# A change to a kernel

A Trainium2 kernel in Tile for eight cores. Each change is traced through the code before it is run; then its result is given, and at the end why.

## The inputs

From the reference program:

~~~python
D_MODEL = 1024
BATCH = 1
SEQ = 2048
DEPTH = 2
CHUNK = 64
HEAD_DIM = 64
ROPE_THETA = 10000.0
EPS = 1e-6
NEG_INF = -1e30
A_Q_HEADS = 8
A_KV_HEADS = 2
A_WINDOW = 128
A_WIN_CHUNKS = A_WINDOW // CHUNK
B_HEADS = 8
B_PREV_CHUNKS = 8
B_MAX_REL = 128
C_HEADS = 8
C_V_DIM = 2 * HEAD_DIM
Q_BLOCK = 128
A_Q = A_Q_HEADS * HEAD_DIM
A_KV = A_KV_HEADS * HEAD_DIM
A_W = A_Q
B_W = B_HEADS * HEAD_DIM
EVEN_IN = A_Q + 2 * A_KV + A_W + 4 * B_W
EVEN_MIX = A_W + B_W
C_QK = C_HEADS * 2 * HEAD_DIM
C_W = C_HEADS * C_V_DIM
ODD_IN = 2 * C_QK + 2 * C_W
N_EVEN = (DEPTH + 1) // 2
N_ODD = DEPTH // 2
EVEN_SIZES = (A_Q, A_KV, A_KV, A_W, B_W, B_W, B_W, B_W)
kernel_name = "chunk_causal_hybrid_swa_relbias_diffattn"
_drawn_inputs = setup_float32
def setup_float32(seed: int = 0) -> dict:
    key = jax.random.key(0)
    ks = jax.random.split(key, 24)
    f32 = jnp.float32
    def gain(k, shape):
        return jnp.ones(shape, f32) + 0.02 * jax.random.normal(k, shape, f32)
    return {
        "x": jax.random.normal(ks[0], (BATCH, SEQ, D_MODEL), f32),
        "ev_norm": gain(ks[1], (N_EVEN, D_MODEL)),
        "ev_w_in": jax.random.normal(ks[2], (N_EVEN, D_MODEL, EVEN_IN), f32) * D_MODEL ** -0.5,
        "ev_w_out": jax.random.normal(ks[3], (N_EVEN, EVEN_MIX, D_MODEL), f32) * EVEN_MIX ** -0.5,
        "ev_a_q_norm": gain(ks[4], (N_EVEN, HEAD_DIM)),
        "ev_a_k_norm": gain(ks[5], (N_EVEN, HEAD_DIM)),
        "ev_a_sinks": jax.random.normal(ks[6], (N_EVEN, A_Q_HEADS), f32),
        "ev_b_q_norm": gain(ks[7], (N_EVEN, HEAD_DIM)),
        "ev_b_k_norm": gain(ks[8], (N_EVEN, HEAD_DIM)),
        "ev_b_rel_bias": 0.5 * jax.random.normal(ks[9], (N_EVEN, B_HEADS, 2 * B_MAX_REL + 1), f32),
        "od_norm": gain(ks[10], (N_ODD, D_MODEL)),
        "od_w_in": jax.random.normal(ks[11], (N_ODD, D_MODEL, ODD_IN), f32) * D_MODEL ** -0.5,
        "od_w_out": jax.random.normal(ks[12], (N_ODD, C_W, D_MODEL), f32) * C_W ** -0.5,
        "od_q_norm": gain(ks[13], (N_ODD, HEAD_DIM)),
        "od_k_norm": gain(ks[14], (N_ODD, HEAD_DIM)),
        "od_lambda_q1": 0.1 * jax.random.normal(ks[15], (N_ODD, HEAD_DIM), f32),
        "od_lambda_k1": 0.1 * jax.random.normal(ks[16], (N_ODD, HEAD_DIM), f32),
        "od_lambda_q2": 0.1 * jax.random.normal(ks[17], (N_ODD, HEAD_DIM), f32),
        "od_lambda_k2": 0.1 * jax.random.normal(ks[18], (N_ODD, HEAD_DIM), f32),
        "od_subln": gain(ks[19], (N_ODD, C_V_DIM)),
    }
def setup_float32(seed=0):
    import zlib
    import numpy as np
    out = dict(_drawn_inputs(seed))
    spreads = {}
    factors = {'ev_norm': 8.0,
     'ev_a_q_norm': 8.0,
     'ev_a_k_norm': 8.0,
     'ev_a_sinks': 8.0,
     'ev_b_q_norm': 8.0,
     'ev_b_k_norm': 8.0,
     'ev_b_rel_bias': 2.875,
     'od_norm': 3.695,
     'od_q_norm': 7.012,
     'od_k_norm': 7.223,
     'od_lambda_q1': 2.692,
     'od_lambda_k1': 3.707,
     'od_lambda_q2': 2.876,
     'od_lambda_k2': 5.849,
     'od_subln': 8.0}
    for name, (base, spread) in spreads.items():
        noise = np.random.default_rng([zlib.crc32(name.encode()), seed]).standard_normal(out[name].shape)
        drawn = base * np.exp(spread * noise) if base else spread * noise
        out[name] = __import__('jax').numpy.asarray(drawn.astype(out[name].dtype))
    for name, factor in factors.items():
        out[name] = (out[name] * factor).astype(out[name].dtype)
    return out
def setup_inputs():
    return {k: jnp.asarray(v).astype(jnp.bfloat16) for k, v in setup_float32(0).items()}
~~~

## The kernel

This version passes the check below.

~~~python
import math
import numpy as np
import concourse.bass as bass
import concourse.tile as tile
from concourse import mybir
from concourse.masks import make_identity
F32 = mybir.dt.float32
F16 = mybir.dt.float16
BF16 = mybir.dt.bfloat16
ACT = mybir.ActivationFunctionType
ALU = mybir.AluOpType
AX = mybir.AxisListType
S, D, P, NT = 2048, 1024, 128, 16
EPS = 1e-6
BIG = 60000.0
GROUPS = [list(range(8))]
EVEN_OFF = dict(aq=0, ak=512, av=640, ag=768, bq=1280, bk=1792, bv=2304, bg=2816)
def input_shard_spec():
    eight = ("core_a", "core_b", "hbm")
    return {
        "ev_a_sinks": (None, eight),
        "ev_b_rel_bias": (None, eight, None),
    }
def _tables():
    inv = 1.0 / (10000.0 ** (np.arange(0, 64, 2, dtype=np.float32) / np.float32(64)))
    ang = np.arange(S, dtype=np.float32)[:, None] * inv[None, :].astype(np.float32)
    cos, sin = np.cos(ang).astype(np.float32), np.sin(ang).astype(np.float32)
    tok = lambda a: np.ascontiguousarray(a.reshape(NT, P, 32).transpose(1, 0, 2))
    ch = np.arange(S) // 64
    oh16 = (ch[None, :] % 16 == np.arange(16)[:, None]).astype(np.float32)
    oh32 = (ch[None, :] == np.arange(32)[:, None]).astype(np.float32)
    qa = np.zeros((16, S), np.float32)
    qb = np.zeros((32, S), np.float32)
    for t in range(NT):
        for cq in (2 * t, 2 * t + 1):
            cols = slice(cq * 64, cq * 64 + 64)
            okA = {(cq - j) % 16 for j in range(3)}
            okB = {(cq - j) % 16 for j in range(9)}
            for j in range(16):
                qa[j, cols] = 0.0 if j in okA else -BIG
                qb[j, cols] = 0.0 if j in okB else -BIG
            for c in range(2 * t - 8, 2 * t - 2):
                qb[16 + c % 16, cols] = 1.0
    qc = np.where(np.arange(32)[:, None] <= ch[None, :], 0.0, -BIG).astype(np.float32)
    auxA = np.stack([qa, oh16 * BIG], 1)
    auxB = np.stack([qb, np.concatenate([oh16 * BIG, oh16], 0)], 1)
    auxC = np.concatenate([np.stack([qc, oh32 * BIG], 1), np.zeros((32, 2, S), np.float32)], 0)
    return tok(cos), tok(sin), auxA.astype(np.float16), auxB.astype(np.float16), auxC.astype(np.float16)
def kernel(tc, ins, outs):
    nc = tc.nc
    out = outs[0]
    cos_np, sin_np, auxA_np, auxB_np, auxC_np = _tables()
    cos_d = nc.inline_tensor(cos_np, name="cos_tab")
    sin_d = nc.inline_tensor(sin_np, name="sin_tab")
    auxA_d = nc.inline_tensor(auxA_np, name="aux_a")
    auxB_d = nc.inline_tensor(auxB_np, name="aux_b")
    auxC_d = nc.inline_tensor(auxC_np, name="aux_c")
    lam_init = 0.8 - 0.6 * math.exp(-0.3)
    V, A, G, PE = nc.vector, nc.scalar, nc.gpsimd, nc.tensor
    pid = nc.partition_id()
    from contextlib import ExitStack
    with ExitStack() as es:
        es.enter_context(nc.allow_non_contiguous_dma(reason="small gathers"))
        es.enter_context(nc.allow_low_precision(reason="fp16 operands"))
        cst = es.enter_context(tc.tile_pool(name="cst", bufs=1))
        wk = es.enter_context(tc.tile_pool(name="wk", bufs=3))
        sm = es.enter_context(tc.tile_pool(name="sm", bufs=6))
        l1s = ExitStack()
        l1p = l1s.enter_context(tc.tile_pool(name="l1p", bufs=1))
        xo = cst.tile([P, 2, D], BF16, name="xo")
        mhalf = cst.tile([P, 4], F32, name="mhalf")
        V.memset(mhalf[:], -0.5)
        warm = cst.tile([P, 1], F32, name="warm")
        A.activation(warm[:], mhalf[:, 0:1], ACT.Exp)
        g1 = cst.tile([P, D], BF16, name="g1", tag="gd")
        nc.sync.dma_start(out=xo[:, 0, :], in_=ins["x"][0, bass.ds(pid * 128, 128), :])
        A.dma_start(out=g1[:], in_=ins["ev_norm"][0].partition_broadcast(P))
        nc.sync.dma_start(out=xo[:, 1, :], in_=ins["x"][0, bass.ds(pid * 128 + 1024, 128), :])
        def bload(ap1d, n, name, q=G):
            t = cst.tile([P, n], BF16, name=name)
            q.dma_start(out=t[:], in_=ap1d.partition_broadcast(P))
            return t
        gaq = bload(ins["ev_a_q_norm"][0], 64, "gaq")
        gak = bload(ins["ev_a_k_norm"][0], 64, "gak")
        gbq = bload(ins["ev_b_q_norm"][0], 64, "gbq")
        gbk = bload(ins["ev_b_k_norm"][0], 64, "gbk")
        gq2 = bload(ins["od_q_norm"][0], 64, "gq2")
        gk2 = bload(ins["od_k_norm"][0], 64, "gk2")
        cosT = cst.tile([P, NT, 32], F32, name="cosT", tag="yr0")
        sinT = cst.tile([P, NT, 32], F32, name="sinT", tag="yr1")
        nc.sync.dma_start(out=cosT[:], in_=cos_d[:])
        nc.sync.dma_start(out=sinT[:], in_=sin_d[:])
        w1 = cst.tile([P, 8, 512], BF16, name="w1")
        w1v = ins["ev_w_in"][0].rearrange("(k p) n -> p k n", p=P)
        kvh = (pid // 4) * 64
        hq = pid * 64
        secs = [("aq", hq), ("bq", hq), ("ak", kvh), ("bk", hq), ("av", kvh), ("bv", hq), ("ag", hq), ("bg", hq)]
        for j, (nm, off) in enumerate(secs):
            nc.sync.dma_start(out=w1[:, :, j * 64:(j + 1) * 64], in_=w1v[:, :, bass.ds(off + EVEN_OFF[nm], 64)])
        idb = cst.tile([P, P], BF16, name="idb")
        make_identity(nc, idb[:])
        idh = cst.tile([P, P], F16, name="idh")
        V.tensor_copy(idh[:], idb[:])
        Q1 = cst.tile([P, 2, S], F16, name="Q1")
        Q2 = cst.tile([P, 2, S], F16, name="Q2")
        hT = [cst.tile([P, 1024], F16, name=f"hT{h}") for h in range(2)]
        yT = [cst.tile([P, 8, 128], F16, name=f"yT{h}") for h in range(2)]
        x2 = cst.tile([P, 2, D], F32, name="x2")
        def rms_scale(dst, ssq, inv_n, eps, n):
            t = sm.tile([P, n], F32, name="rms_t", tag=f"rms{n}")
            V.tensor_scalar(t[:], ssq, inv_n, eps, ALU.mult, ALU.add)
            G.tensor_tensor(dst, t[:], mhalf[:, 0:n], ALU.pow)
        def a2a(src, dst):
            with tc.collective(replica_groups=GROUPS, shared_outs=[dst[:]], sems=1) as cc:
                (recv,) = cc.sems
                inc = cc.remote_dma_broadcast_einops(dst[:], src[:], remote_sem=recv, rearrange="R p S c -> S p R c")
                cc.wait_inc(recv, inc, acquire=[dst[:]])
        def gather(src, dst):
            with tc.collective(replica_groups=GROUPS, shared_outs=[dst[:]], sems=1) as cc:
                (recv,) = cc.sems
                inc = cc.remote_dma_broadcast_einops(dst[:], src[:], remote_sem=recv, repeat="R p f -> S p R f")
                cc.wait_inc(recv, inc, acquire=[dst[:]])
        pst = ExitStack()
        ps_ = pst.enter_context(tc.tile_pool(name="ps1", bufs=1, space=bass.MemoryType.PSUM))
        class PS:
            def tile(self, shape, dt, name=None, tag=None):
                tag = tag or name
                return ps_.tile(shape, dt, name=name, tag=tag, bufs={"pj": 2, "S": 2}.get(tag, 1))
        ps = PS()
        hn = {}
        def norm(src, gain, h):
            h16 = wk.tile([P, D], F16, name="h16", bufs=1)
            ss = sm.tile([P, 1], F32, name="ss2")
            A.activation(h16[:], src, ACT.Square, accum_out=ss[:])
            rs = sm.tile([P, 1], F32, name="rs2")
            rms_scale(rs[:], ss[:], 1.0 / D, EPS, 1)
            V.scalar_tensor_tensor(h16[:], src, rs[:], gain[:], ALU.mult, ALU.mult)
            hn[h] = h16
        def norm_a(src, h):
            h16 = wk.tile([P, D], F16, name="h16", bufs=1)
            ss = sm.tile([P, 1], F32, name="ss2")
            A.activation(h16[:], src, ACT.Square, accum_out=ss[:])
            rs = sm.tile([P, 1], F32, name="rs2")
            rms_scale(rs[:], ss[:], 1.0 / D, EPS, 1)
            hn[h] = (h16, rs)
        def norm_b(src, gain, h):
            h16, rs = hn[h]
            V.scalar_tensor_tensor(h16[:], src, rs[:], gain[:], ALU.mult, ALU.mult)
            hn[h] = h16
        def spread(h, dst):
            h16 = hn[h]
            th = ps.tile([P, 8, P], F16, name="thp", tag="pt")
            for k in range(8):
                PE.transpose(th[:, k, :], h16[:, k * P:(k + 1) * P], idh[:])
            A.copy(hT[h][:], th[:].rearrange("p k c -> p (k c)"))
            gather(hT[h], dst)
        hA1 = [cst.tile([P, 8, 1024], F16, name=f"hB{h}", tag=f"xh{h}") for h in range(2)]
        for h in range(2):
            norm(xo[:, h, :], g1, h)
            spread(h, hA1[h])
        QKa = l1p.tile([P, 2, S], F16, name="QKa")
        QKb = l1p.tile([P, 2, S], F16, name="QKb")
        V.memset(QKa[64:128], 0.0)
        V.memset(QKb[0:64], 0.0)
        nc.sync.dma_start(out=QKa[64:80], in_=auxA_d[:])
        nc.sync.dma_start(out=QKb[0:32], in_=auxB_d[:])
        rel = ins["ev_b_rel_bias"]
        T = nc.dram_tensor("rel_ext", [1, 384], BF16)
        r1 = rel[0, 0:1, :]
        nc.sync.dma_start(out=T[0:1, 0:256], in_=r1[:, 1:257])
        nc.sync.dma_start(out=T[0, 256:383].unsqueeze(1), in_=r1[0, 256:257].partition_broadcast(127))
        biasn = l1p.tile([P, 256], BF16, name="biasn")
        hk = wk.tile([P, 256], BF16, name="hk", tag="th", bufs=2)
        nc.sync.dma_start(out=hk[:], in_=bass.AP(T[:].tensor, 0, [[1, P], [1, 256]]))
        V.tensor_copy(biasn[:], hk[:, ::-1])
        cfb = cst.tile([P, 1], BF16, name="cfb")
        V.memset(cfb[:], 1.0)
        nc.sync.dma_start(out=cfb[16:32], in_=r1[0, 256:257].partition_broadcast(16))
        V.tensor_scalar(QKb[0:32, 0, :], QKb[0:32, 0, :], cfb[0:32], None, ALU.mult)
        sinkb = cst.tile([P, 1], BF16, name="sinkb")
        nc.sync.dma_start(out=sinkb[:], in_=ins["ev_a_sinks"][0].partition_broadcast(P))
        sink = cst.tile([P, 1], F32, name="sink")
        V.tensor_copy(sink[:], sinkb[:])
        nsk = cst.tile([P, 2], F32, name="nsk")
        V.memset(nsk[:], 3.0e38)
        V.tensor_scalar(nsk[:, 0:1], sinkb[:], -1.0, None, ALU.mult)
        def rope_tables(gq, gk, nm, pool):
            g = cst.tile([P, 2, 64], F32, name="gt" + nm)
            gn = cst.tile([P, 2, 64], F32, name="gn" + nm)
            V.tensor_scalar(g[:, 0, :], gq[:], 0.125, None, ALU.mult)
            V.tensor_copy(g[:, 1, :], gk[:])
            V.tensor_scalar(gn[:, :, 0:32], g[:, :, 32:64], -1.0, None, ALU.mult)
            V.tensor_copy(gn[:, :, 32:64], g[:, :, 0:32])
            c = pool.tile([P, NT, 2, 64], F32, name="C" + nm)
            s = pool.tile([P, NT, 2, 64], F32, name="Sn" + nm)
            for j in range(2):
                for tab, gg, dst in ((cosT, g, c), (sinT, gn, s)):
                    V.tensor_tensor(
                        dst[:, :, j, :].rearrange("p t (h d) -> p t h d", h=2),
                        tab[:].unsqueeze(2).to_broadcast([P, NT, 2, 32]),
                        gg[:, j, :].rearrange("p (h d) -> p h d", h=2).unsqueeze(1).to_broadcast([P, NT, 2, 32]),
                        ALU.mult)
            return c, s
        C1, S1 = rope_tables(gaq, gak, "1", l1p)
        gb = cst.tile([P, 2, 64], F32, name="gb")
        V.tensor_scalar(gb[:, 0, :], gbq[:], 0.125, None, ALU.mult)
        V.tensor_copy(gb[:, 1, :], gbk[:])
        w2 = cst.tile([P, 8, 512], BF16, name="w2")
        w2v = ins["od_w_in"][0].rearrange("(k p) n -> p k n", p=P)
        for j in range(4):
            nc.sync.dma_start(out=w2[:, :, j * 128:(j + 1) * 128], in_=w2v[:, :, bass.ds(pid * 128 + j * 1024, 128)])
        wo1 = cst.tile([P, 8, D], BF16, name="wo1", tag="wo")
        nc.sync.dma_start(out=wo1[0:64], in_=ins["ev_w_out"][0, 0:512, :].rearrange("(r p) n -> p r n", p=64))
        nc.sync.dma_start(out=wo1[64:128], in_=ins["ev_w_out"][0, 512:1024, :].rearrange("(r p) n -> p r n", p=64))
        g2 = cst.tile([P, D], BF16, name="g2", tag="gd")
        nc.sync.dma_start(out=g2[:], in_=ins["od_norm"][0].partition_broadcast(P))
        sub = bload(ins["od_subln"][0], 128, "sub", nc.sync)
        nc.sync.dma_start(out=Q1[64:128], in_=auxC_d[:])
        nc.sync.dma_start(out=Q2[0:64], in_=auxC_d[:])
        subs = cst.tile([P, 128], F32, name="subs")
        V.tensor_scalar(subs[:], sub[:], 0.5 * (1.0 - lam_init), None, ALU.mult)
        lqs = [bload(ins["od_lambda_" + n][0], 64, "l" + n, nc.sync) for n in ("q1", "k1", "q2", "k2")]
        lsum = cst.tile([P, 2], F32, name="lsum")
        ltmp = cst.tile([P, 64], F32, name="ltmp")
        for j in range(2):
            V.tensor_tensor(ltmp[:], lqs[2 * j][:], lqs[2 * j + 1][:], ALU.mult)
            V.tensor_reduce(lsum[:, j:j + 1], ltmp[:], AX.X, ALU.add)
        lexp = cst.tile([P, 2], F32, name="lexp")
        A.activation(lexp[:], lsum[:], ACT.Exp)
        nlam = cst.tile([P, 1], F32, name="nlam")
        V.tensor_tensor(nlam[:], lexp[:, 1:2], lexp[:, 0:1], ALU.subtract)
        V.tensor_scalar(nlam[:], nlam[:], -lam_init, None, ALU.add)
        yr = [cst.tile([P, 8, 128], F16, name=f"yr{h}", tag=f"yr{h}") for h in range(2)]
        V1 = l1p.tile([P, NT, 128], F16, name="V1")
        V2 = cst.tile([P, NT, 128], F16, name="V2")
        SG = cst.tile([P, NT, 128], F16, name="SG")
        hA = [cst.tile([P, 8, 1024], F16, name=f"hA{h}", tag=f"xh{h}") for h in range(2)]
        def qk_norm(pj, eps):
            sq = wk.tile([P, 256], F32, name="sq", bufs=2)
            A.activation(sq[:], pj[:, 0:256], ACT.Square)
            ss = sm.tile([P, 4], F32, name="ss")
            V.tensor_reduce(ss[:], sq[:].rearrange("p (g d) -> p g d", g=4), AX.X, ALU.add)
            rs = sm.tile([P, 4], F32, name="rs")
            rms_scale(rs[:], ss[:], 1.0 / 64, eps, 4)
            qn = wk.tile([P, 4, 64], F32, name="qn", bufs=2)
            V.tensor_tensor(qn[:], pj[:, 0:256].rearrange("p (g d) -> p g d", g=4),
                            rs[:].unsqueeze(2).to_broadcast([P, 4, 64]), ALU.mult)
            return qn
        def put_qk(ps, qk16, dlo, dhi, t):
            tq = ps.tile([P, 2, P], F16, name="tq", tag="x")
            for j in range(2):
                PE.transpose(tq[:, j, :], qk16[:, j * 128:(j + 1) * 128], idh[:])
            c = slice(t * P, (t + 1) * P)
            V.tensor_copy(dlo[0:64, :, c], tq[0:64])
            A.copy(dhi[64:128, :, c], tq[64:128])
        st = {}
        rt2 = []
        dr = {}
        def live(t):
            return 0 <= t < NT
        def project1(t, ks):
            if not live(t):
                return
            if ks[0] == 0:
                st[t] = dict(pj=ps.tile([P, 512], F32, name="pj"))
            pj = st[t]["pj"]
            for k in ks:
                PE.matmul(pj[:], hA1[t // 8][:, t % 8, k * P:(k + 1) * P], w1[:, k, :], start=(k == 0), stop=(k == 7))
        def squares1(t):
            if not live(t):
                return
            d = st[t]
            d["sq"] = wk.tile([P, 256], F32, name="sq", bufs=2)
            A.activation(d["sq"][:], d["pj"][:, 0:256], ACT.Square)
        def gates1(t):
            if not live(t):
                return
            d = st[t]
            A.activation(V1[:, t, :], d["pj"][:, 256:384], ACT.Copy, scale=0.5)
            d["th"] = wk.tile([P, 128], F32, name="th", bufs=2)
            A.activation(d["th"][:], d["pj"][:, 384:512], ACT.Tanh, scale=0.5)
            ss = sm.tile([P, 4], F32, name="ss")
            V.tensor_reduce(ss[:], d["sq"][:].rearrange("p (g d) -> p g d", g=4), AX.X, ALU.add)
            d["rs"] = sm.tile([P, 4], F32, name="rs")
            rms_scale(d["rs"][:], ss[:], 1.0 / 64, EPS, 4)
        def swish1(t):
            if not live(t):
                return
            d = st[t]
            d["sg"] = wk.tile([P, 128], F32, name="sg", bufs=6)
            V.scalar_tensor_tensor(d["sg"][:], d["th"][:], 1.0, d["pj"][:, 384:512], ALU.add, ALU.mult)
        def rotate1(t):
            if not live(t):
                return
            d = st[t]
            qn = wk.tile([P, 4, 64], F32, name="qn", bufs=2)
            V.tensor_tensor(qn[:], d["pj"][:, 0:256].rearrange("p (g d) -> p g d", g=4),
                            d["rs"][:].unsqueeze(2).to_broadcast([P, 4, 64]), ALU.mult)
            qk16 = wk.tile([P, 2, 2, 64], F16, name="qk16")
            q4 = qn[:].rearrange("p (a b) d -> p a b d", a=2)
            G.tensor_tensor(qk16[:, :, 1, :], q4[:, :, 1, :], gb[:], ALU.mult)
            t1 = wk.tile([P, 2, 64], F32, name="t1", bufs=2)
            t2 = wk.tile([P, 2, 64], F32, name="t2", bufs=2)
            G.tensor_tensor(t1[:], q4[:, :, 0, :], C1[:, t], ALU.mult)
            for h in range(2):
                G.tensor_tensor(t2[:, :, h * 32:h * 32 + 32], q4[:, :, 0, 32 - h * 32:64 - h * 32],
                                S1[:, t, :, h * 32:h * 32 + 32], ALU.mult)
            G.tensor_tensor(qk16[:, :, 0, :], t1[:], t2[:], ALU.add)
            d["qk"] = qk16
        def turn1(t):
            if live(t):
                put_qk(ps, st[t]["qk"][:].rearrange("p a b d -> p (a b d)"), QKa, QKb, t)
        def geom1(t):
            n0 = max(0, t - 1)
            nn = (t + 1 - n0) * P
            f0 = max(0, t - 4)
            nf = max(0, (t - 1 - f0)) * P
            return n0, nn, f0, nf, 256 - nn, 512 - nn, 512 + nf
        def score1(t):
            if not live(t):
                return
            n0, nn, f0, nf, a0, b0, b1 = geom1(t)
            Sx = ps.tile([P, 1024], F32, name="Sx", tag="S")
            q = slice(t * P, (t + 1) * P)
            PE.matmul(Sx[:, a0:256], QKa[:, 0, q], QKa[:, 1, n0 * P:(t + 1) * P], start=True, stop=True)
            PE.matmul(Sx[:, b0:512], QKb[:, 0, q], QKb[:, 1, n0 * P:(t + 1) * P], start=True, stop=False)
            PE.matmul(Sx[:, b0:512], idb[:], biasn[:, 256 - nn:256], start=False, stop=True)
            if nf:
                PE.matmul(Sx[:, 512:b1], QKb[:, 0, q], QKb[:, 1, f0 * P:f0 * P + nf], start=True, stop=True)
            st[t]["S"] = Sx
        def peaks1(t):
            if not live(t):
                return
            n0, nn, f0, nf, a0, b0, b1 = geom1(t)
            Sx = st[t]["S"]
            nm = sm.tile([P, 2], F32, name="nm")
            V.tensor_reduce(nm[:, 0:1], Sx[:, a0:256], AX.X, ALU.max, negate=True)
            V.tensor_reduce(nm[:, 1:2], Sx[:, b0:b1], AX.X, ALU.max, negate=True)
            V.tensor_tensor(nm[:], nm[:], nsk[:], ALU.min)
            st[t]["nm"] = nm
        def exps1(t):
            if not live(t):
                return
            n0, nn, f0, nf, a0, b0, b1 = geom1(t)
            d = st[t]
            Sx, nm = d["S"], d["nm"]
            d["p"] = p = wk.tile([P, 1024], F16, name="p1", bufs=2)
            d["l"] = l = sm.tile([P, 2], F32, name="l")
            d["es"] = es = sm.tile([P, 1], F32, name="es")
            A.activation(p[:, a0:256], Sx[:, a0:256], ACT.Exp, bias=nm[:, 0:1], accum_out=l[:, 0:1])
            A.activation(p[:, b0:b1], Sx[:, b0:b1], ACT.Exp, bias=nm[:, 1:2], accum_out=l[:, 1:2])
            A.activation(es[:], sink[:], ACT.Exp, bias=nm[:, 0:1])
        def sums1(t):
            if not live(t):
                return
            d = st[t]
            V.tensor_tensor(d["l"][:, 0:1], d["l"][:, 0:1], d["es"][:], ALU.add)
            d["r"] = sm.tile([P, 2], F32, name="r")
            V.reciprocal(d["r"][:], d["l"][:])
        def flip1(t):
            if not live(t):
                return
            n0, nn, f0, nf, a0, b0, b1 = geom1(t)
            d = st[t]
            cols = [a0 + i * P for i in range(nn // P)] + [b0 + i * P for i in range(nn // P)] + [512 + i * P for i in range(nf // P)]
            d["pt"] = ps.tile([P, 8, P], F16, name="pt")
            for i, c in enumerate(cols):
                PE.transpose(d["pt"][:, i, :], d["p"][:, c:c + P], idh[:])
        def land1(t):
            if not live(t):
                return
            n0, nn, f0, nf, a0, b0, b1 = geom1(t)
            n = 2 * (nn // P) + nf // P
            d = st[t]
            d["pts"] = wk.tile([P, 8, P], F16, name="pts", bufs=2)
            A.copy(d["pts"][:, 0:n, :], d["pt"][:, 0:n, :])
        def mix1(t):
            if not live(t):
                return
            n0, nn, f0, nf, a0, b0, b1 = geom1(t)
            d = st[t]
            kts = [n0 + i for i in range(nn // P)] * 2 + [f0 + i for i in range(nf // P)]
            na, n = nn // P, len(kts)
            o = ps.tile([P, 128], F32, name="o", tag="x")
            for i in range(n):
                lo = 0 if i < na else 64
                PE.matmul(o[:, lo:lo + 64], d["pts"][:, i, :], V1[:, kts[i], lo:lo + 64],
                          start=(i == 0 or i == na), stop=(i == na - 1 or i == n - 1))
            d["y"] = y = wk.tile([P, 128], F16, name="y1")
            for j in range(2):
                c = slice(j * 64, j * 64 + 64)
                V.scalar_tensor_tensor(y[:, c], o[:, c], d["r"][:, j:j + 1], d["sg"][:, c], ALU.mult, ALU.mult)
        def tail1(t):
            if not live(t):
                return
            y = st.pop(t)["y"]
            ty = ps.tile([P, P], F16, name="ty", tag="x")
            PE.transpose(ty[:], y[:], idh[:])
            dr[t] = ty
        def drop1(t):
            if live(t):
                V.tensor_copy(yT[t // 8][:, t % 8, :], dr.pop(t)[:])
        pos = {}
        def out1(h, n, tag):
            pos[h, n] = po = ps.tile([P, 512], F32, name="po", tag=tag)
            c = slice(n * 512, (n + 1) * 512)
            for k in range(8):
                PE.matmul(po[:], yr[h][:, k, :], wo1[:, k, c], start=(k == 0), stop=(k == 7))
        def add1(h, n):
            c = slice(n * 512, (n + 1) * 512)
            V.tensor_tensor(x2[:, h, c], pos.pop((h, n))[:], xo[:, h, c], ALU.add)
        def project2(t, ks):
            if not live(t):
                return
            if ks[0] == 0:
                st[t] = dict(pj=ps.tile([P, 512], F32, name="pj", tag=("pj", "S")[t % 2]))
            pj = st[t]["pj"]
            for k in ks:
                PE.matmul(pj[:], hA[t // 8][:, t % 8, k * P:(k + 1) * P], w2[:, k, :], start=(k == 0), stop=(k == 7))
        def gates2(t):
            if not live(t):
                return
            d = st[t]
            A.copy(V2[:, t, :], d["pj"][:, 256:384])
            d["th"] = wk.tile([P, 128], F32, name="th", bufs=2)
            A.activation(d["th"][:], d["pj"][:, 384:512], ACT.Tanh, scale=0.5)
            ss = sm.tile([P, 4], F32, name="ss")
            V.tensor_reduce(ss[:], d["sq"][:].rearrange("p (g d) -> p g d", g=4), AX.X, ALU.add)
            d["rs"] = sm.tile([P, 4], F32, name="rs")
            rms_scale(d["rs"][:], ss[:], 1.0 / 64, EPS, 4)
            sg = wk.tile([P, 128], F32, name="sg", bufs=6)
            V.scalar_tensor_tensor(sg[:], d["th"][:], 1.0, d["pj"][:, 384:512], ALU.add, ALU.mult)
            V.tensor_tensor(SG[:, t, :], sg[:], subs[:], ALU.mult)
        def rotate2(t):
            if not live(t):
                return
            C2, S2 = rt2
            d = st[t]
            qn = wk.tile([P, 4, 64], F32, name="qn", bufs=2)
            V.tensor_tensor(qn[:], d["pj"][:, 0:256].rearrange("p (g d) -> p g d", g=4),
                            d["rs"][:].unsqueeze(2).to_broadcast([P, 4, 64]), ALU.mult)
            q4 = qn[:].rearrange("p (a b) d -> p a b d", a=2)
            t1 = wk.tile([P, 2, 2, 64], F32, name="u1", tag="t1", bufs=2)
            t2 = wk.tile([P, 2, 2, 64], F32, name="u2", tag="t2", bufs=2)
            bc = lambda a, n: a.unsqueeze(2).to_broadcast([P, 2, 2, n])
            for hh, E in ((0, G), (1, V)):
                E.tensor_tensor(t2[:, :, :, hh * 32:hh * 32 + 32], q4[:, :, :, 32 - hh * 32:64 - hh * 32],
                                bc(S2[:, t, :, hh * 32:hh * 32 + 32], 32), ALU.mult)
            V.tensor_tensor(t1[:], q4, bc(C2[:, t], 64), ALU.mult)
            qk16 = wk.tile([P, 256], F16, name="qk16b", tag="qk16")
            G.tensor_tensor(qk16[:], t1[:].rearrange("p a b d -> p (a b d)"), t2[:].rearrange("p a b d -> p (a b d)"), ALU.add)
            d["qk"] = qk16
        def turn2(t):
            if live(t):
                put_qk(ps, st.pop(t)["qk"][:], Q1, Q2, t)
        def step1(s):
            land1(s - 5)
            gates1(s - 1)
            project1(s, (0, 1, 2))
            drop1(s - 6)
            sums1(s - 5)
            turn1(s - 2)
            swish1(s - 1)
            if s == 15:
                add1(0, 0)
                add1(0, 1)
            exps1(s - 4)
            if s == 15:
                norm_a(x2[:, 0, :], 0)
            project1(s, (3, 4))
            score1(s - 3)
            rotate1(s - 1)
            if s == 16:
                norm_b(x2[:, 0, :], g2, 0)
                spread(0, hA[0])
            if s == 13:
                a2a(yT[0], yr[0])
            mix1(s - 5)
            peaks1(s - 3)
            project1(s, (5, 6, 7))
            squares1(s)
            flip1(s - 4)
            tail1(s - 5)
            if s == 14:
                out1(0, 0, "S")
                out1(0, 1, "pt")
        rt2.extend(rope_tables(gq2, gk2, "2", cst))
        with tc.manual_schedule(engines={mybir.EngineType.PE, mybir.EngineType.Activation, mybir.EngineType.DVE, mybir.EngineType.Pool}):
            def step2(s_):
                gates2(s_ - 1)
                project2(s_, (0, 1, 2, 3))
                rotate2(s_ - 1)
                project2(s_, (4, 5, 6, 7))
                if live(s_):
                    squares1(s_)
                turn2(s_ - 2)
            LAP = 2
            for s_ in range(NT + 6):
                step1(s_)
                if s_ >= NT + 6 - LAP:
                    step2(s_ - (NT + 6 - LAP))
            a2a(yT[1], yr[1])
            for s_ in range(LAP, NT + 2):
                step2(s_)
                if s_ == LAP:
                    out1(1, 0, "S")
                    out1(1, 1, "pt")
                    add1(1, 0)
                    add1(1, 1)
                    norm_a(x2[:, 1, :], 1)
                    norm_b(x2[:, 1, :], g2, 1)
                if s_ == LAP + 1:
                    spread(1, hA[1])
        l1s.close()
        wo2 = cst.tile([P, 8, D], BF16, name="wo2", tag="wo")
        nc.sync.dma_start(out=wo2[:], in_=ins["od_w_out"][0].rearrange("(r p) n -> p r n", p=P))
        l2p = es.enter_context(tc.tile_pool(name="l2p", bufs=1, reuse_waits="tile"))
        wc = es.enter_context(tc.tile_pool(name="wc", bufs=2, reuse_waits="tile"))
        yT2 = [l2p.tile([P, 8, 128], F16, name=f"zT{h}") for h in range(2)]
        yr2 = [l2p.tile([P, 8, 128], F16, name=f"zr{h}") for h in range(2)]
        fin = [l2p.tile([P, D], BF16, name=f"fin{h}") for h in range(2)]
        pst.close()
        ps2_ = es.enter_context(tc.tile_pool(name="ps2", bufs=1, space=bass.MemoryType.PSUM, reuse_waits="tile"))
        class PS2:
            def tile(self, shape, dt, name=None, tag=None):
                tag = tag or name
                return ps2_.tile(shape, dt, name=name, tag=tag, bufs=2)
        ps = PS2()
        s2 = {}
        flip_eng = [0]
        def unit_list(i):
            n = i + 1
            chunks = [(c, min(n, c + 8)) for c in range(0, n, 8)]
            return [(i, ci, m, k0, k1) for ci, (k0, k1) in enumerate(chunks) for m in range(2)]
        def scores2(u):
            i, ci, m, k0, k1 = u
            if i not in s2:
                s2[i] = dict(nm=sm.tile([P, 2, 2], F32, name="nm2"), l=sm.tile([P, 2, 2], F32, name="l2"), pm={})
            d = s2[i]
            Q = (Q1, Q2)[m]
            w = (k1 - k0) * P
            q = slice(i * P, (i + 1) * P)
            d["S", ci, m] = Sx = ps.tile([P, 1024], F32, name="Sx", tag="S")
            for c0 in range(0, w, 512):
                c1 = min(w, c0 + 512)
                PE.matmul(Sx[:, c0:c1], Q[:, 0, q], Q[:, 1, k0 * P + c0:k0 * P + c1], start=True, stop=True)
        def peaks2(u):
            i, ci, m, k0, k1 = u
            d = s2[i]
            w = (k1 - k0) * P
            V.tensor_reduce(d["nm"][:, m, ci:ci + 1], d["S", ci, m][:, 0:w], AX.X, ALU.max, negate=True)
        def exps2(u):
            i, ci, m, k0, k1 = u
            d = s2[i]
            w = (k1 - k0) * P
            d["pm"][ci, m] = pm = wc.tile([P, 1024], F16, name="pm", bufs=13)
            A.activation(pm[:, 0:w], d.pop(("S", ci, m))[:, 0:w], ACT.Exp, bias=d["nm"][:, m, ci:ci + 1],
                         accum_out=d["l"][:, m, ci:ci + 1])
        def alphas2(i):
            d = s2[i]
            nm = d["nm"]
            if i >= 8:
                mn = sm.tile([P, 2], F32, name="mn")
                V.tensor_tensor(mn[:], nm[:, :, 0], nm[:, :, 1], ALU.min)
                d["al"] = al = sm.tile([P, 2, 2], F32, name="al")
                for m in range(2):
                    A.activation(al[:, m, :], nm[:, m, :], ACT.Exp, scale=-1.0, bias=mn[:, m:m + 1])
        def stats2(i):
            d = s2[i]
            l = d["l"]
            nch = 1 + i // 8
            d["r"] = r = sm.tile([P, 2], F32, name="r2")
            lt = l[:, :, 0]
            d1s = [idh]
            if nch == 2:
                al = d["al"]
                la = sm.tile([P, 2, 2], F32, name="la")
                G.tensor_tensor(la[:], l[:], al[:], ALU.mult)
                ltt = sm.tile([P, 2], F32, name="ltt")
                G.tensor_tensor(ltt[:], la[:, :, 0], la[:, :, 1], ALU.add)
                lt = ltt[:]
                d1s = [wc.tile([P, P], F16, name=f"d1{ci}") for ci in range(2)]
                for ci in range(2):
                    G.tensor_scalar(d1s[ci][:], idh[:], al[:, 0, ci:ci + 1], None, ALU.mult)
            V.reciprocal(r[:], lt)
            be = sm.tile([P, 1], F32, name="be")
            V.scalar_tensor_tensor(be[:], lt[:, 0:1], nlam[:], r[:, 1:2], ALU.mult, ALU.mult)
            d["dg"] = dg = []
            for ci in range(nch):
                d2 = wc.tile([P, P], F16, name=f"d2{ci}")
                if nch == 1:
                    V.tensor_scalar(d2[:], idh[:], be[:], None, ALU.mult)
                else:
                    V.tensor_scalar(d2[:], idh[:], d["al"][:, 1, ci:ci + 1], be[:], ALU.mult, ALU.mult)
                dg.append((d1s[ci], d2))
        def turn_group(i, g0):
            d = s2[i]
            n = i + 1
            g1_ = min(n, g0 + 4)
            at = ps.tile([P, 4, P], F32, name="at")
            ci = g0 // 8
            d1, d2 = d["dg"][ci]
            for k in range(g0, g1_):
                c = slice((k - 8 * ci) * P, (k - 8 * ci + 1) * P)
                PE.matmul(at[:, k - g0, :], d["pm"][ci, 0][:, c], d1[:], start=True, stop=False)
                PE.matmul(at[:, k - g0, :], d["pm"][ci, 1][:, c], d2[:], start=False, stop=True)
            d["at", g0] = at
        def land_group(i, g0):
            d = s2[i]
            w = min(i + 1, g0 + 4) - g0
            ats = wc.tile([P, 4, P], F16, name="ats", bufs=3)
            flip_eng[0] += 1
            eng = V.tensor_copy if flip_eng[0] % 5 == 0 else A.copy
            eng(ats[:, 0:w], d.pop(("at", g0))[:, 0:w])
            d["ats", g0] = ats
        def mix_group(i, g0):
            d = s2[i]
            n = i + 1
            if g0 == 0:
                d["ob"] = ps.tile([P, 256], F32, name="o")
                d["o"] = d["ob"][:, 0:128]
            o, ats = d["o"], d.pop(("ats", g0))
            for k in range(g0, min(n, g0 + 4)):
                PE.matmul(o, ats[:, k - g0, :], V2[:, k, :], start=(k == 0), stop=(k == n - 1))
        def scale2(i):
                d = s2[i]
                r, o = d["r"], d["o"]
                jk = wc.tile([P, 128], F16, name="jk", bufs=1)
                ss = sm.tile([P, 1], F32, name="sso")
                A.activation(jk[:], o, ACT.Square, scale=r[:, 0:1], accum_out=ss[:])
                t = sm.tile([P, 1], F32, name="rst")
                G.tensor_scalar(t[:], ss[:], 1.0 / 128, EPS, ALU.mult, ALU.add)
                rs = sm.tile([P, 1], F32, name="rso")
                G.tensor_tensor(rs[:], t[:], mhalf[:, 0:1], ALU.pow)
                f = sm.tile([P, 1], F32, name="f")
                G.tensor_tensor(f[:], rs[:], r[:, 0:1], ALU.mult)
                d["f"] = f
        def shape2(i):
            d = s2[i]
            d["y"] = y = wc.tile([P, 128], F16, name="y2")
            V.scalar_tensor_tensor(y[:], d["o"], d["f"][:], SG[:, i, :], ALU.mult, ALU.mult)
        def tail2(i):
            d = s2[i]
            d["ty"] = d["ob"][:, 128:192].bitcast(F16)
            PE.transpose(d["ty"], d["y"][:], idh[:])
        def drop2(i):
            V.tensor_copy(yT2[i // 8][:, i % 8, :], s2.pop(i)["ty"])
        fa = [cst.tile([P, 2, 8, 512], BF16, name=f"fa{h}", tag=f"xh{h}") for h in range(2)]
        def out2(h, n):
            po = ps.tile([P, 512], F32, name="po2", tag="at")
            c = slice(n * 512, (n + 1) * 512)
            for k in range(8):
                PE.matmul(po[:], yr2[h][:, k, :], wo2[:, k, c], start=(k == 0), stop=(k == 7))
            V.tensor_tensor(fin[h][:, c], po[:], x2[:, h, c], ALU.add)
        def deliver(h, n):
            c = slice(n * 512, (n + 1) * 512)
            gather(fin[h][:, c], fa[h][:, n])
            ov = out[0, h * 1024:(h + 1) * 1024, c].rearrange("(r p) d -> p r d", p=P)
            nc.sync.dma_start(out=ov, in_=fa[h][:, n])
        order = list(range(8)) + list(range(15, 7, -1))
        units = [u for i in order for u in unit_list(i)]
        NU = len(units)
        plan = {}
        def at_tick(j, kind, f, *a):
            plan.setdefault((j, kind), []).append((f, a))
        def fire(j, kind):
            for f, a in plan.pop((j, kind), []):
                f(*a)
        def arrive(j, i):
            drop2(i)
            if i == 7:
                a2a(yT2[0], yr2[0])
                at_tick(j + 5, "pe", out2, 0, 0)
                at_tick(j + 7, "pe", out2, 0, 1)
                at_tick(j + 9, "pe", deliver, 0, 0)
                at_tick(j + 10, "pe", deliver, 0, 1)
            if i == order[-1]:
                a2a(yT2[1], yr2[1])
                for n in range(2):
                    out2(1, n)
                    deliver(1, n)
        with tc.manual_schedule(engines={mybir.EngineType.PE, mybir.EngineType.Activation, mybir.EngineType.DVE, mybir.EngineType.Pool}):
            groups, pend, done = [], None, None
            scores2(units[0])
            peaks2(units[0])
            j = 0
            while j < NU or groups or pend or plan:
                fire(j, "act")
                if j + 1 < NU:
                    scores2(units[j + 1])
                last = j < NU and (j + 1 == NU or units[j + 1][0] != units[j][0])
                if j < NU:
                    exps2(units[j])
                if last:
                    alphas2(units[j][0])
                if done is not None and done < 8:
                    fire(j, "dve")
                    stats2(done)
                if j + 1 < NU:
                    peaks2(units[j + 1])
                fire(j, "dve")
                if done is not None and done >= 8:
                    stats2(done)
                done = units[j][0] if last else None
                g = None
                if groups and groups[0][0] <= j:
                    g = groups.pop(0)[1:]
                    turn_group(*g)
                    land_group(*g)
                if pend:
                    mix_group(*pend)
                    i = pend[0]
                    if pend[1] + 4 > i:
                        at_tick(j + 1, "act", scale2, i)
                        at_tick(j + 2, "dve", shape2, i)
                        big = int(i >= 8)
                        at_tick(j + 2 + big, "pe", tail2, i)
                        at_tick(j + 3 + big, "dve", arrive, j + 3 + big, i)
                fire(j, "pe")
                pend = g
                if last:
                    groups.extend((j + 2 + units[j][0] // 8, units[j][0], g0) for g0 in range(0, units[j][0] + 1, 4))
                j += 1
~~~

## The check

Each version is built for the chip and then run in the instruction-level simulator with its race detector on. The run must end, and the outputs must be finite and agree with the reference within bounds. A version can fail by a data race, a semaphore race, a deadlock, NaN or inf, wrong values, a read of memory that it has not written, or a refusal by the build. The simulator fills memory that was never written with NaN and refuses most reads of bytes that still belong to an earlier tile. Tile gives a tile its slot at its first write; tiles of one tag take their slots in the order in which the code first writes them, while other ready work may be reordered; a deadlock over slots is found when the kernel is built. The race detector takes semaphore waits and drains, with what follows from them, as order. Queue order serves between TensorE's matmuls and transposes, except in the row-tile case below; on another engine it does not order a compute instruction's write after an earlier compute instruction's read, whatever the distance. It also counts as data races, when nothing orders them, two engines on one PSUM bank and 32-partition quadrant, reads included; two matmuls from different row tiles of one tiling mode into one bank and quadrant; and two Pool instructions in which different Q7 cores both read or both write the same 16 partitions, the cores being counted from each operand's start partition. A wait on an engine's compute instruction covers its earlier compute instructions. Most reads of SBUF or PSUM bytes last written under another tensor's name are refused, padding included.

## Change 1, to the kernel above

~~~diff
--- before.py
+++ after.py
@@ -120,8 +120,7 @@
                 (recv,) = cc.sems
                 inc = cc.remote_dma_broadcast_einops(dst[:], src[:], remote_sem=recv, repeat="R p f -> S p R f")
                 cc.wait_inc(recv, inc, acquire=[dst[:]])
-        pst = ExitStack()
-        ps_ = pst.enter_context(tc.tile_pool(name="ps1", bufs=1, space=bass.MemoryType.PSUM))
+        ps_ = es.enter_context(tc.tile_pool(name="ps1", bufs=1, space=bass.MemoryType.PSUM))
         class PS:
             def tile(self, shape, dt, name=None, tag=None):
                 tag = tag or name
@@ -413,7 +412,7 @@
             if not live(t):
                 return
             if ks[0] == 0:
-                st[t] = dict(pj=ps.tile([P, 512], F32, name="pj", tag=("pj", "S")[t % 2]))
+                st[t] = dict(pj=ps.tile([P, 512], F32, name="pj", tag=("pj", "pj", "pt")[t % 3]))
             pj = st[t]["pj"]
             for k in ks:
                 PE.matmul(pj[:], hA[t // 8][:, t % 8, k * P:(k + 1) * P], w2[:, k, :], start=(k == 0), stop=(k == 7))
@@ -424,13 +423,19 @@
             A.copy(V2[:, t, :], d["pj"][:, 256:384])
             d["th"] = wk.tile([P, 128], F32, name="th", bufs=2)
             A.activation(d["th"][:], d["pj"][:, 384:512], ACT.Tanh, scale=0.5)
+            sg = wk.tile([P, 128], F32, name="sg", bufs=6)
+            V.scalar_tensor_tensor(sg[:], d["th"][:], 1.0, d["pj"][:, 384:512], ALU.add, ALU.mult)
+            V.tensor_tensor(SG[:, t, :], sg[:], subs[:], ALU.mult)
+        def powers2(t):
+            if not live(t):
+                return
+            d = st[t]
+            d["sq"] = wk.tile([P, 256], F32, name="sq", bufs=2)
+            A.activation(d["sq"][:], d["pj"][:, 0:256], ACT.Square)
             ss = sm.tile([P, 4], F32, name="ss")
             V.tensor_reduce(ss[:], d["sq"][:].rearrange("p (g d) -> p g d", g=4), AX.X, ALU.add)
             d["rs"] = sm.tile([P, 4], F32, name="rs")
             rms_scale(d["rs"][:], ss[:], 1.0 / 64, EPS, 4)
-            sg = wk.tile([P, 128], F32, name="sg", bufs=6)
-            V.scalar_tensor_tensor(sg[:], d["th"][:], 1.0, d["pj"][:, 384:512], ALU.add, ALU.mult)
-            V.tensor_tensor(SG[:, t, :], sg[:], subs[:], ALU.mult)
         def rotate2(t):
             if not live(t):
                 return
@@ -487,24 +492,22 @@
         rt2.extend(rope_tables(gq2, gk2, "2", cst))
         with tc.manual_schedule(engines={mybir.EngineType.PE, mybir.EngineType.Activation, mybir.EngineType.DVE, mybir.EngineType.Pool}):
             def step2(s_):
-                gates2(s_ - 1)
-                project2(s_, (0, 1, 2, 3))
+                project2(s_, (0, 1, 2, 3, 4, 5, 6, 7))
+                powers2(s_)
                 rotate2(s_ - 1)
-                project2(s_, (4, 5, 6, 7))
-                if live(s_):
-                    squares1(s_)
                 turn2(s_ - 2)
+                gates2(s_)
             LAP = 2
             for s_ in range(NT + 6):
                 step1(s_)
                 if s_ >= NT + 6 - LAP:
                     step2(s_ - (NT + 6 - LAP))
             a2a(yT[1], yr[1])
-            for s_ in range(LAP, NT + 2):
+            for s_ in range(LAP, NT):
                 step2(s_)
                 if s_ == LAP:
                     out1(1, 0, "S")
-                    out1(1, 1, "pt")
+                    out1(1, 1, "S")
                     add1(1, 0)
                     add1(1, 1)
                     norm_a(x2[:, 1, :], 1)
@@ -519,13 +522,6 @@
         yT2 = [l2p.tile([P, 8, 128], F16, name=f"zT{h}") for h in range(2)]
         yr2 = [l2p.tile([P, 8, 128], F16, name=f"zr{h}") for h in range(2)]
         fin = [l2p.tile([P, D], BF16, name=f"fin{h}") for h in range(2)]
-        pst.close()
-        ps2_ = es.enter_context(tc.tile_pool(name="ps2", bufs=1, space=bass.MemoryType.PSUM, reuse_waits="tile"))
-        class PS2:
-            def tile(self, shape, dt, name=None, tag=None):
-                tag = tag or name
-                return ps2_.tile(shape, dt, name=name, tag=tag, bufs=2)
-        ps = PS2()
         s2 = {}
         flip_eng = [0]
         def unit_list(i):
@@ -584,20 +580,21 @@
                     G.tensor_scalar(d1s[ci][:], idh[:], al[:, 0, ci:ci + 1], None, ALU.mult)
             V.reciprocal(r[:], lt)
             be = sm.tile([P, 1], F32, name="be")
-            V.scalar_tensor_tensor(be[:], lt[:, 0:1], nlam[:], r[:, 1:2], ALU.mult, ALU.mult)
+            G.tensor_tensor(be[:], lt[:, 0:1], r[:, 1:2], ALU.mult)
+            G.tensor_tensor(be[:], be[:], nlam[:], ALU.mult)
             d["dg"] = dg = []
             for ci in range(nch):
                 d2 = wc.tile([P, P], F16, name=f"d2{ci}")
                 if nch == 1:
-                    V.tensor_scalar(d2[:], idh[:], be[:], None, ALU.mult)
+                    G.tensor_scalar(d2[:], idh[:], be[:], None, ALU.mult)
                 else:
-                    V.tensor_scalar(d2[:], idh[:], d["al"][:, 1, ci:ci + 1], be[:], ALU.mult, ALU.mult)
+                    G.tensor_scalar(d2[:], idh[:], d["al"][:, 1, ci:ci + 1], be[:], ALU.mult, ALU.mult)
                 dg.append((d1s[ci], d2))
         def turn_group(i, g0):
             d = s2[i]
             n = i + 1
             g1_ = min(n, g0 + 4)
-            at = ps.tile([P, 4, P], F32, name="at")
+            at = ps.tile([P, 4, P], F32, name="at", tag="pj")
             ci = g0 // 8
             d1, d2 = d["dg"][ci]
             for k in range(g0, g1_):
@@ -610,14 +607,14 @@
             w = min(i + 1, g0 + 4) - g0
             ats = wc.tile([P, 4, P], F16, name="ats", bufs=3)
             flip_eng[0] += 1
-            eng = V.tensor_copy if flip_eng[0] % 5 == 0 else A.copy
+            eng = V.tensor_copy if flip_eng[0] % 5 in (0, 2) else A.copy
             eng(ats[:, 0:w], d.pop(("at", g0))[:, 0:w])
             d["ats", g0] = ats
         def mix_group(i, g0):
             d = s2[i]
             n = i + 1
             if g0 == 0:
-                d["ob"] = ps.tile([P, 256], F32, name="o")
+                d["ob"] = ps.tile([P, 256], F32, name="o", tag=("x", "pt")[i % 2])
                 d["o"] = d["ob"][:, 0:128]
             o, ats = d["o"], d.pop(("ats", g0))
             for k in range(g0, min(n, g0 + 4)):
@@ -647,7 +644,7 @@
             V.tensor_copy(yT2[i // 8][:, i % 8, :], s2.pop(i)["ty"])
         fa = [cst.tile([P, 2, 8, 512], BF16, name=f"fa{h}", tag=f"xh{h}") for h in range(2)]
         def out2(h, n):
-            po = ps.tile([P, 512], F32, name="po2", tag="at")
+            po = ps.tile([P, 512], F32, name="po2", tag="pj")
             c = slice(n * 512, (n + 1) * 512)
             for k in range(8):
                 PE.matmul(po[:], yr2[h][:, k, :], wo2[:, k, c], start=(k == 0), stop=(k == 7))
@@ -681,10 +678,13 @@
                     deliver(1, n)
         with tc.manual_schedule(engines={mybir.EngineType.PE, mybir.EngineType.Activation, mybir.EngineType.DVE, mybir.EngineType.Pool}):
             groups, pend, done = [], None, None
+            step2(NT)
             scores2(units[0])
             peaks2(units[0])
             j = 0
             while j < NU or groups or pend or plan:
+                if j == 1:
+                    step2(NT + 1)
                 fire(j, "act")
                 if j + 1 < NU:
                     scores2(units[j + 1])
@@ -693,13 +693,10 @@
                     exps2(units[j])
                 if last:
                     alphas2(units[j][0])
-                if done is not None and done < 8:
-                    fire(j, "dve")
-                    stats2(done)
                 if j + 1 < NU:
                     peaks2(units[j + 1])
                 fire(j, "dve")
-                if done is not None and done >= 8:
+                if done is not None:
                     stats2(done)
                 done = units[j][0] if last else None
                 g = None
@@ -713,11 +710,11 @@
                     if pend[1] + 4 > i:
                         at_tick(j + 1, "act", scale2, i)
                         at_tick(j + 2, "dve", shape2, i)
-                        big = int(i >= 8)
+                        big = 1
                         at_tick(j + 2 + big, "pe", tail2, i)
                         at_tick(j + 3 + big, "dve", arrive, j + 3 + big, i)
                 fire(j, "pe")
                 pend = g
                 if last:
-                    groups.extend((j + 2 + units[j][0] // 8, units[j][0], g0) for g0 in range(0, units[j][0] + 1, 4))
+                    groups.extend((j + 3, units[j][0], g0) for g0 in range(0, units[j][0] + 1, 4))
                 j += 1
~~~

### Trace

1. The hunks in order.
 - `ps1` is entered on `es` rather than `pst`, so it lives to the end.
 - `project2` takes tags `("pj", "pj", "pt")[t % 3]` instead of `("pj", "S")[t % 2]`.
 - `gates2` loses its square and `rs` part to a new `powers2`; tiles `sq`, `ss`, `rs`.
 - `step2` is reordered: project all k, `powers2(s_)`, `rotate2(s_-1)`, `turn2(s_-2)`, `gates2(s_)`. The loop ends at `NT`, and `out1(1, 1)` moves to tag `S`.
 - `pst.close()`, `ps2` and `PS2` go.
 - In `stats2`, `be` and `d2` move to G.
 - `at` and `po2` take tag `pj`, and `ob` takes `("x", "pt")[i % 2]`. `land_group` sends two in five to V.
 - The tick loop gains `step2(NT)` and `step2(NT + 1)`, has one dve firing place before `stats2`, sets `big = 1`, and sets the group delay to `j + 3`.

2. PSUM space. `bufs={"pj": 2, "S": 2}.get(tag, 1)` gives pj 2 banks, S 2 × 4 KiB = 4 banks, pt 1 and x 1: 8 banks, all of PSUM. `ob` is 1 KiB and `at` 2 KiB, so no slot grows. Before, `ps2` held S 4, at 2 and o 2, also 8. Space closes. The difference to note is that `o` had one tag with 2 slots, and now has two tags with one slot each.

3. `project2` slots. pj holds t = 0, 1, 3, 4, 6, 7, ..., 12, 13, 15, and pt holds 2, 5, 8, 11, 14. Is a slot rewritten before its readers are written? pj t=3 takes the slot of t=0, whose readers are `powers2(0)` and `gates2(0)` in step 0 and `rotate2(0)` in step 1. All precede step 3.
 pt t=2 follows `flip1(15)`, read by `land1(15)` at s=20. `spread(1, hA[1])` at s_=3 takes pt after `rotate2(2)` in step 3. pt t=5 comes after the `hT` copy. The last, t=15 on pj, follows t=12, last read in step 13. These close.

4. `out1(1, 0, "S")` and `out1(1, 1, "S")` take the two S slots of `score1(14)` and `score1(15)`, whose `exps1` reads came by s=19. `add1` empties both in the same trip. `project2` no longer uses S. Closed.

5. `powers2` makes `sq`, `ss` and `rs` at step t, and `rotate2(t)` reads `d["rs"]` at step t+1. `st.pop(t)` is in `turn2(t)` at step t+2, after `gates2(t)` at step t. No key is missing. `sq` has 2 slots and its reduce follows at once.

6. After `l1s.close()`, `step2(16)` runs `rotate2(15)` and `turn2(14)`, and `step2(17)` runs `turn2(15)`. These touch `st`, `wk`, `C2`/`S2` (in `cst`), Q1 and Q2, and nothing in `l1p`. Q columns of t=15 and t=14 are needed by units of i=15 and i=14, which start at j=16 and j=20, after the write at j=1. Closed.

7. G operands in `stats2`: `lt` (`l` or `ltt`), `r`, `nlam`, `idh` and `al` are all SBUF, so the rule in the Trainium skill's "PSUM" page that GpSimd cannot touch PSUM is not met. The in-place `be` multiply works partition by partition, each Q7 core on its own 16, with all operands starting at partition 0. Closed.

8. The one-slot tags x and pt for `ob`. First the tick of each event. For i<8 there are two units, so `last` falls at j = 2i+1, and groups are ready at 2i+4. One group is popped per tick, and `pend = g` puts its mix one tick later. If the last mix is at tick L, then scale2 is at L+1, shape2 at L+2, tail2 at L+3 in "pe" and arrive at L+4 in "dve".
 Within a tick the order is fire act, scores, exps, peaks, fire dve, stats, turn, land, mix, fire pe.

9. First trips. i=0: ready 4, mix at 5, tail2 at 8, `drop2(0)` at 9 in dve. i=2 (tag x again): ready 8, mix at 9, after the dve firing. The slot is free by the written order. i=1: mix 7, drop 11; i=3 (pt): mix 11. That also holds with nothing to spare. i=2: drop at 13; i=4: last unit at j=9, ready 12, first mix at 13. It holds.

10. Middle trip. i=4 has n=5 and so two groups, g0=0 and g0=4, popped at 12 and 13 and mixed at 13 and 14. The test `pend[1] + 4 > i` is 4 > 4, false, for the first and 8 > 4 for the second, so L=14. Then scale2 is at 15, shape2 at 16, `tail2(4)` at 17 in "pe" and `drop2(4)` at 18.
 i=6: last unit at j=13, ready 16. i=5 used pops 14 and 15, so there is no backlog; `turn_group(6, 0)` is at 16 and `mix_group(6, 0)` at 17.

11. Does that mix meet a live slot? At tick 17 the code runs `mix_group(*pend)` before `fire(j, "pe")`. `mix_group(6, 0)` does `d["ob"] = ps.tile([P, 256], F32, name="o", tag=("x", "pt")[i % 2])`, tag x, one slot, and its first matmul is the first write. That slot belongs to `ob(4)`.
 `ob(4)` still has accesses to come: `PE.transpose(d["ty"], d["y"][:], idh[:])`, where `d["ty"]` is `d["ob"][:, 128:192]`, on PE later in the same tick, and `drop2(4)` on V at tick 18.

12. Could PE take the transpose first? The block is `tc.manual_schedule(engines={PE, Activation, DVE, Pool})`, so PE keeps the written order. The matmul of `mix_group(6, 0)` waits for the release of `ob(4)`; the release needs `tail2(4)`, which sits behind that matmul on PE. It is a cycle on one queue, whatever the timing of the other engines.

13. Check against the passing constants. There i=4 was ready at 11, mixed at 12 and 13, tail2 (`big` = 0) at 15 and drop at 16 in dve; i=6 was ready at 15 and mixed at 16, after that dve firing. So the old two-slot rotation fitted by the written order, and the alternating tags give the same reuse distance of two. The new constants shift mixes by one but drops by two, which removes the margin.

14. Other places. i=5 and i=7 on pt: `ob(5)` has L=16, tail2 at 19 and drop at 20, while `mix_group(7, 0)` is at 19. Same fault. i=7 and i=15 on pt: L=20, tail2 at 23, drop 24; i=15 has last unit 19, ready 22, mix 23. Same fault. For pj, each `at` is landed in its own tick, so two slots suffice.

15. Ranking. No race or wrong value was found in steps 2 to 7. The cycle in steps 11 and 12 is certain on every schedule that keeps PE's written order, and is met when slots are assigned at build time. The forecast is a deadlock over the x slot between `mix_group(6, 0)` and `tail2(4)`.

Verdict before the run: it deadlocks (chance of passing: 4 in 100).

### Result

The version deadlocked.

~~~text
concourse.bass_interp.DeadlockException: Deadlock detected!
Tile o_2612 (needed by I-2613, InstMatmult from kernel.py::621) is waiting for a slot of tag 'x' of pool 'ps1' (bufs=1); all of that tag's slots are held by o_2499.
If the tiles on a line above must be live at the same time, raise bufs= for their tag or give some of them another tag.
Core 0, ins I-2614, InstMatmult from kernel.py::621 deadlocked waiting for instruction I-2613, InstMatmult from kernel.py::621 to start in instruction I-2614
Core 0, ins I-2615, InstMatmult from kernel.py::621 deadlocked waiting for instruction I-2614, InstMatmult from kernel.py::621 to start in instruction I-2615
Core 0, ins I-2617, InstMatmult from kernel.py::642 deadlocked waiting for instruction I-2616, InstMatmult from kernel.py::621 to start in instruction I-2617
Core 0, ins I-2619, InstMatmult from kernel.py::542 deadlocked waiting for instruction I-2617, InstMatmult from kernel.py::642 to start in instruction I-2619
Core 0, ins I-2620, InstMatmult from kernel.py::542 deadlocked waiting for instruction I-2619, InstMatmult from kernel.py::542 to start in instruction I-2620
Core 0, ins I-2623, InstTensorReduce from kernel.py::547 deadlocked waiting for instruction I-2620, InstMatmult from kernel.py::542 to complete in instruction I-2623
Core 0, ins I-2623, InstTensorReduce from kernel.py::547 deadlocked waiting for instruction I-2619, InstMatmult from kernel.py::542 to complete in instruction I-2623
Core 0, ins I-2624, InstTensorCopy from kernel.py::644 deadlocked waiting for instruction I-2617, InstMatmult from kernel.py::642 to complete in instruction I-2624
Core 0, ins I-2624, InstTensorCopy from kernel.py::644 deadlocked waiting for instruction I-2623, InstTens
~~~

## Trying a fix

Steps 11 to 14 found it: `o_2612` is `ob(6)`, written first by I-2613; `o_2499` is `ob(4)`. Its transpose I-2617 and copy I-2624 stand behind that matmul. `big = 1` is the line at fault; the drop must precede the next same-tag mix.

~~~diff
--- before.py
+++ after.py
@@ -711,5 +711,5 @@
                         at_tick(j + 1, "act", scale2, i)
                         at_tick(j + 2, "dve", shape2, i)
-                        big = 1
+                        big = int(i >= 8)
                         at_tick(j + 2 + big, "pe", tail2, i)
                         at_tick(j + 3 + big, "dve", arrive, j + 3 + big, i)
~~~

Tail2 for i<8 moves to L+2 and the drop to L+3. Drops of 4, 5 and 7 fall at 17, 19 and 23, before mixes of 6, 7 and 15 in those same ticks. From 15 down, drops such as 30, 34, 38 and 42 precede mixes 31, 35, 39 and 43. No slot or space is added; `pm` and `d2` still rotate in time. The risk is a later fault that the build stop hid. Chance of passing: 87 in 100.

The patched version passed the check.

The run confirms that `big = int(i >= 8)` removes the slot deadlock and that no fault hidden behind it fails the check; the patched version was not run on a chip. The patch cures the fault and keeps the one-slot tags. It gives up `big = 1` for blocks below 8, that is, the extra tick before their tail and drop. The other hunks passed together, so none is proven alone.

## Why change 1 failed

The deciding rule is one slot for tag `x` plus PE's written order under `manual_schedule`, from the code and the message: a first write cannot get the slot when the old tile's last PE access is written behind it.

The original kernel also wrote `mix_group` before `fire(j, "pe")`. There the group delay `j + 2` for these blocks and `big` = 0 put block 4's drop at 16 in "dve", before block 6's mix at 16, so its two `o` slots sufficed. The group delay moves these mixes and drops alike; only `big` = 1 moved block 4's drop past block 6's mix, and the patch, which keeps `j + 3`, bears that out.

On a chip. The build stops while the instructions are being ordered, so no program exists and nothing reaches a chip.

The trace in hindsight. The forecast was right, and steps 11 and 12 decided it. Three side remarks are false, and none touches the forecast. Step 13's equal reuse distance of two fails where `order` turns: blocks 7 and 15 are neighbours there and both take `pt`, a distance of one. Step 6 is one tick late: `scores2(units[j + 1])` writes the first scores of blocks 15 and 14 at ticks 15 and 19, still after the write at tick 1. Step 1 takes the square from `gates2`, but it stood in `step2` as `squares1(s_)`; `gates2` lost only the reduce and `rs`.

Step 14's two further clashes on `pt` are right for the failing version, though its run stopped before them. The patched version lacks them. The stop settles nothing about races or wrong values in steps 3 to 7. The patched version keeps those changes, so its pass supports them in the simulator.

To carry over. When a change to a hand-ordered tick loop delays a tile's last use, brings a later tile's first write forward or changes the slots of its tag, tabulate each last use and the first write that needs its slot by tick and by place within the tick. If no other slot of the tag can come free, a first write placed ahead of the old tile's last use on a queue kept in written order can never get the slot.
